# A change to a kernel

A Trainium2 kernel in raw Bass. Each change is traced through the code before it is run; then its result is given, and at the end why.

## The inputs

From the reference program:

~~~python
D_MODEL = 1024
BATCH = 1
SEQ = 512
DEPTH = 2
N_A = DEPTH // 2
N_B = DEPTH - N_A
D_FF = 2816
NORM_EPS = 1e-6
RW_HEAD_DIM = 64
RW_HEADS = D_MODEL // RW_HEAD_DIM
LORA_DECAY = 64
LORA_ICLR = 64
LORA_GATE = 160
RW_GN_EPS = 64e-5
NSA_HEADS = 16
NSA_GROUPS = 4
HEADS_PER_GROUP = NSA_HEADS // NSA_GROUPS
HEAD_DIM = D_MODEL // NSA_HEADS
L_CMP = 32
D_CMP = 16
L_SEL = 64
N_SEL = 16
WINDOW = 512
CMP_HIDDEN = 256
Q_BLK = 32
ROPE_THETA = 10000.0
FORCE_SCORE = 1e6
NEG_INF = -1e30
kernel_name = 'rwkv7_nsa_yoco_macaron'
~~~

The reference program's inputs, by name, type and shape:

~~~text
x: float32 [1, 512, 1024]
norm_ffn1: float32 [2, 1024]
ffn1_w_gate: float32 [2, 1024, 2816]
ffn1_w_up: float32 [2, 1024, 2816]
ffn1_w_down: float32 [2, 2816, 1024]
norm_mix: float32 [2, 1024]
norm_ffn2: float32 [2, 1024]
ffn2_w_gate: float32 [2, 1024, 2816]
ffn2_w_up: float32 [2, 1024, 2816]
ffn2_w_down: float32 [2, 2816, 1024]
rw_mu: float32 [1, 6, 1024]
rw_w_rkv: float32 [1, 3, 1024, 1024]
rw_w0: float32 [1, 1024]
rw_w_lora_a: float32 [1, 1024, 64]
rw_w_lora_b: float32 [1, 64, 1024]
rw_a0: float32 [1, 1024]
rw_a_lora_a: float32 [1, 1024, 64]
rw_a_lora_b: float32 [1, 64, 1024]
rw_g_lora_a: float32 [1, 1024, 160]
rw_g_lora_b: float32 [1, 160, 1024]
rw_k_k: float32 [1, 1024]
rw_k_a: float32 [1, 1024]
rw_r_k: float32 [1, 16, 64]
rw_gn_w: float32 [1, 1024]
rw_gn_b: float32 [1, 1024]
rw_w_o: float32 [1, 1024, 1024]
kv_norm: float32 [1024]
kv_w: float32 [1024, 1536]
kv_k_norm: float32 [3, 64]
cmp_pos_k: float32 [32, 64]
cmp_k_w1: float32 [2048, 256]
cmp_k_w2: float32 [256, 64]
cmp_pos_v: float32 [32, 64]
cmp_v_w1: float32 [2048, 256]
cmp_v_w2: float32 [256, 64]
nsa_w_q: float32 [1, 1024, 1072]
nsa_q_norm: float32 [1, 64]
nsa_w_o: float32 [1, 1024, 1024]
~~~

## The kernel

This version passes the check below. Parts that the changes do not touch are left out, as marked.

~~~python
from contextlib import ExitStack
import numpy as np
import concourse.bass as bass
from concourse import mybir
ALU = mybir.AluOpType
ACT = mybir.ActivationFunctionType
AX = mybir.AxisListType
F32 = mybir.dt.float32
F32R = mybir.dt.float32r
P = 128
T = 512
D = 1024
ND = D // P
F = 2816
NF = F // P
KMAX = 8
# ... lines 17 to 25 left out
        self.nc, self.ins, self.consts = nc, ins, consts
        sb = lambda name, shape, dt=F32: ctx.enter_context(nc.sbuf_tensor(name, shape, dt))
        self.x = sb("x_res", [P, ND, T])
        self.ones = sb("ones", [P, P])
        self.head_ones = sb("head_ones", [P, P])
        self.ident = sb("ident", [P, P])
        self.eps = sb("eps", [P, 2])
        self.row, n = {}, 0
# ... lines 34 to 49 left out
    core.whi = sb("w_hi", [P, SLOTS, KMAX, P], F32R)
    core.wlo = sb("w_lo", [P, SLOTS, KMAX, P], F32R)
def open_stage(core, ctx, tag, names):
    nc = core.nc
    s = {n: nc.alloc_semaphore(f"{n}_{tag}") for n in names}
    sb = lambda name, shape, dt=F32: ctx.enter_context(nc.sbuf_tensor(f"{name}_{tag}", shape, dt))
    ps = lambda name, shape: ctx.enter_context(nc.psum_tensor(f"{name}_{tag}", shape, F32))
# ... lines 57 to 70 left out
def done(unit):
    return unit + (SLOTS + 1)
# ... lines 73 to 78 left out
def load_unit(sp, s, core, slot, count, source, cols=None):
# ... lines 80 to 82 left out
def split_unit(dve, s, core, slot, rounds, count, k, m=P, cols=None):
# ... lines 84 to 92 left out
    nc.vector.tensor_tensor(lo, raw, fp(hi), ALU.subtract).then_inc(s["w_ready"], 1)
def three_passes(core, out, slot, k, hi, lo, first, last):
    nc = core.nc
    whi, wlo = core.whi[:, slot, k], core.wlo[:, slot, k]
    nc.tensor.matmul(out, whi, hi, start=first, stop=False)
    nc.tensor.matmul(out, whi, lo, start=False, stop=False)
    return nc.tensor.matmul(out, wlo, hi, start=False, stop=last)
NORM_SEMS = ["h_hi", "h_lo", "ms_mm", "ms", "rstd", "sq_0", "sq_sum_0"]
def square_tiles(core, act, s, x_done=None, sq="sq", sq_sum="sq_sum"):
# ... lines 102 to 107 left out
def sum_squares(core, pool, s, sq="sq", sq_sum="sq_sum"):
# ... lines 109 to 112 left out
        before = core.sq_sum[:] if d else core.zero[:, 0:1].to_broadcast([P, T])
# ... lines 114 to 116 left out
    def __init__(self, core, s, sb, p_ms, gain, first=False):
        self.first = first
        self.core, self.s, self.gain, self.p_ms = core, s, gain, p_ms
# ... lines 120 to 124 left out
        core, s = self.core, self.s
        A = core.nc.scalar.activation
# ... lines 127 to 152 left out
def ffn(core, tag, x_gain, w_gate, w_up, w_down, ahead):
# ... lines 154 to 158 left out
    with ExitStack() as ctx:
        s, sb, ps = open_stage(core, ctx, tag, FFN_SEMS)
# ... lines 161 to 164 left out
        ahi = sb("ahi", [P, KMAX, T], F32R)
        alo = sb("alo", [P, KMAX, T], F32R)
        p_gate = ps("p_gate", [P, 2, T])
        p_up = ps("p_up", [P, 2, T])
        p_down = ps("p_down", [P, 2, T])
# ... lines 170 to 172 left out
        def _(sp):
            unit = 0
            for f0, nf in groups:
                skip = 1 if f0 == 0 else 0
                with sp.Fori(0, nf // 2 - skip) as i:
                    for j in range(4):
                        w = gate if j % 2 == 0 else up
                        src = w[:, :, bass.ds(2 * P * i + (f0 + 2 * skip + j // 2) * P, P)]
                        load_unit(sp, s, core, j, 4 * i + (unit + 4 * skip + j), src)
                unit += 2 * nf
                with sp.Fori(0, ND // 4) as i:
                    for j in range(4):
                        src = down[:, f0:f0 + nf, bass.ds(4 * P * i + j * P, P)]
# ... lines 186 to 191 left out
            dve.sem_inc(s["w_ready"], SLOTS)
            dve.sem_inc(s["gu_free"], 2)
            dve.sem_inc(s["x_done"], 2)
# ... lines 195 to 224 left out
        def _(pe):
            pe.sem_inc(s["w_free"], SLOTS)
            if not norm.first:
                norm.tensor(pe)
            unit, ftile, dtile = 0, 0, 0
            for f0, nf in groups:
# ... lines 231 to 243 left out
                if f0 == 0:
                    gate_up(0, True)
                    with pe.Fori(0, nf // 2 - 1) as i:
                        gate_up(i + 1, False)
                else:
                    with pe.Fori(0, nf // 2) as i:
# ... lines 250 to 265 stand in the diff
        def _(act):
            act.sem_inc(s["silu"], 1)
            norm.scalar(act)
            ftile = 0
            for f0, nf in groups:
# ... lines 271 to 280 left out
            square_tiles(core, act, s, ("x_done", 2 + (len(groups) - 1) * ND + 1))
# ... lines 282 to 284 left out
            pool.sem_inc(s["a_lo"], 1)
# ... lines 286 to 303 left out
MAIN = ("r", "k", "v")
MIX_SEMS = ["raw0", "raw1", "raw2", "raw3", "w_free", "w_hi", "w_ready", "rstd", "h", "ms_mm", "ms",
            "dx", "mix32", "mix_hi", "mix_lo", "out", "st0", "st1", "st2", "st3", "ready", "pad"]
def mix_project(core, tag, rkv, lora):
# ... lines 308 to 311 left out
    first, n = {}, 0
    for name, _, units in PASSES:
        first[name] = n
# ... lines 315 to 320 left out
    def cols(name, m):
        return slice(P - m, P) if name == "la" else slice(0, m)
    with ExitStack() as ctx:
        s, sb, ps = open_stage(core, ctx, tag, MIX_SEMS)
# ... lines 325 to 364 left out
            dve.sem_inc(s["w_ready"], SLOTS)
# ... lines 366 to 400 left out
        def _(act):
# ... lines 402 to 405 left out
            def round_tile(name, m, slot, d):
                act.wait_ge(s["mix32"], m + 1)
                act.wait_ge(s["ready"], 1)
                dst = mhi[:, buf[name], d] if isinstance(d, int) else flat(mhi[:, buf[name], one(d)])
# ... lines 410 to 412 left out
            for name, _, n in PASSES:
                def step(unit, slot, rounds, e, j):
# ... lines 415 to 418 left out
                    if name in MAIN:
# ... lines 420 to 424 left out
                        dst = rkv[MAIN.index(name)].rearrange("(e p) t -> e p t", p=P)[one(e)].rearrange("a p t -> p (a t)")
# ... lines 426 to 436 left out
        def _(pool):
# ... lines 438 to 440 left out
            def low_tile(name, m, slot, d):
                pool.wait_ge(s["mix_hi"], m + 5)
                pool.wait_ge(s["ready"], 1)
                if isinstance(d, int):
                    dst, hi = mlo[:, buf[name], d], fp(mhi[:, buf[name], d])
                else:
                    dst, hi = flat(mlo[:, buf[name], one(d)]), flat(fp(mhi[:, buf[name], one(d)]))
# ... lines 448 to 457 left out
        def _(pe):
            pe.sem_inc(s["w_free"], SLOTS)
            nc.tensor.matmul(p_ms[:], core.ones[:], core.sq_sum[:], start=True, stop=True).then_inc(s["ms_mm"], 1)
            for name, _, n in PASSES:
                if name in complete:
                    pe.wait_ge(s["mix_lo"], complete[name] + 4)
                def step(unit, slot, rounds, e, j):
# ... lines 465 to 471 left out
                    mm.then_inc(s["w_free"], 1)
                units_of(pe, name, step)
    close_stage(core, s)
PAIR_EVENTS = {
# ... lines 476 to 485 stand in the diff
NC_ = T // C
NT = T // P
KAPPA = float(np.exp(-0.5))
# ... lines 489 to 491 left out
def recurrence(core, tag, rkv, lora, yhi, ylo):
    nc, ins = core.nc, core.ins
    with ExitStack() as ctx:
        s, sb, ps = open_stage(core, ctx, tag, list(PAIR_EVENTS) + ["ready", "consts", "pv", "zeroed"])
        def at(eng, p, name, k):
            eng.wait_ge(s[name], p * PAIR_EVENTS[name] + k)
        def plain(eng):
            eng.sem_inc(s["ready"], 1)
        def steps(eng, prepare, step, finish):
# ... lines 501 to 503 left out
            with eng.Fori(0, ND // 2 - 1) as i:
                step(2 * i + 1, 1, False, False)
                step(2 * i + 2, 0, False, False)
            step(ND - 1, 1, False, True)
            for part in range(FINISH_PARTS):
# ... lines 509 to 517 stand in the diff
        pv = sb("pv", [P, ND, 8])
        cur = slots("cur", [P, 8])
        r, k, v = row("r"), row("k"), row("v")
# ... lines 521 to 527 left out
        sqk, kk0, kf, a1 = (row(n) for n in ("sqk", "kk0", "kf", "a1"))
        inv, kp = sqk, kf
        kk, beta = kk0, a1
        rk = core.sq_sum
# ... lines 532 to 558 stand in the diff
                if not first:
                    at(sp, p - 1, "bon", 1)
                    at(sp, p - 1, "tilde", 4)
                    at(sp, p - 1, "pk", 4)
                    at(sp, p - 1, "sqk", 1)
                for c, dst in enumerate((r, k, v)):
                    src = rkv[c].rearrange("(e p) t -> e p t", p=P)[one(p)].rearrange("a p t -> p (a t)")
# ... lines 566 to 570 left out
                cols = bass.ds(p * P, P)
# ... lines 572 to 582 left out
        def _(pe):
            def prepare(p, slot, part):
# ... lines 585 to 604 left out
                if part == 3:
                    at(pe, p, "rk", 1)
                    at(pe, p, "gsb", 1)
                    nc.tensor.matmul(bank[:, 5], core.head_ones[:], rk[:], start=True, stop=True).then_inc(s["bsum"], 1)
                if part >= 4:
# ... lines 610 to 624 stand in the diff
                    at(pe, p, "sqy", 1)
                    nc.tensor.matmul(bank[:, 6], core.head_ones[:], sqy[:], start=True, stop=True).then_inc(s["var"], 1)
# ... lines 627 to 675 stand in the diff
                    if not last and level < 4:
# ... lines 677 to 719 stand in the diff
                        at(pe, p, "z", 1)
                    else:
                        at(pe, p, "state", c - 1)
                    plain(pe)
                    for h in range(2):
                        hp = slice(C * h, C * h + C)
                        state = zq[hp, 0] if c == 1 else st[hp, c]
# ... lines 727 to 737 stand in the diff
                        at(pe, p, "state", 2 * t)
                    plain(pe)
                    for c in (2 * t, 2 * t + 1):
                        for h in range(2):
# ... lines 742 to 749 stand in the diff
                        within(c // 2)
                    chain(c)
                    if c % 2 == 1:
                        before(c // 2)
                        if not last:
                            prepare(p + 1, 1 - slot, 4 + c // 2)
                within(NT - 1)
                before(NT - 1).then_inc(s["y_mm"], 1)
            steps(pe, prepare, step, finish)
        @block.scalar
        def _(act):
            A = nc.scalar.activation
            def prepare(p, slot, part):
# ... lines 763 to 778 left out
                if part == 2:
                    at(act, p, "ce", 1)
                    A(eex[:], ce[:], ACT.Exp, scale=-KAPPA).then_inc(s["eex"], 1)
                    A(ep[:], cc[:], ACT.Exp, scale=-KAPPA).then_inc(s["ep"], 1)
                    A(em[:], cc[:], ACT.Exp, scale=KAPPA).then_inc(s["em"], 1)
                    at(act, p, "qsum", 1)
                    A(q[slot][:], qs[:], ACT.Exp, scale=-KAPPA).then_inc(s["q"], 1)
                    at(act, p, "vturn", 1)
# ... lines 787 to 804 stand in the diff
                    at(act, p, "var", 1)
                    A(rs[:], bank[:, 6], ACT.Ln, scale=1.0 / C, bias=core.eps[:, 1:2]).then_inc(s["lny"], 1)
                    at(act, p, "lny", 1)
                    A(rs[:], rs[:], ACT.Exp, scale=-0.5).then_inc(s["rs"], 1)
                if part == 2:
                    at(act, p, "yn", 3)
                    plain(act)
                    A(flat(yhi[:, one(p)]), yn[:], ACT.Copy).then_inc(s["yhi"], 1)
            def step(p, slot, first, last):
# ... lines 814 to 818 left out
                for part in range(PARTS):
                    if part == 1 and not first:
                        finish(p - 1, 1 - slot, 2)
                    if part == 4:
                        for h in range(2):
                            at(act, p, "au_mm", h + 1)
                            A(au[h][:].rearrange("p t c -> p (t c)"), bank[:, 6 + h], ACT.Copy).then_inc(s["au"], 1)
                    if not last:
                        prepare(p + 1, 1 - slot, part)
            steps(act, prepare, step, finish)
        @block.gpsimd
# ... lines 830 to 836 stand in the diff
                    at(pool, p, "cur", 1)
                    at(pool, p, "loaded", 48)
                    plain(pool)
                    G.tensor_scalar(kk0[:], k[:], c[:, KK:KK + 1], None, ALU.mult).then_inc(s["pk"], 1)
# ... lines 841 to 845 left out
                    G.tensor_tensor(kp[:], k[:], kf[:], ALU.mult).then_inc(s["pk"], 1)
                if part == 1:
                    at(pool, p, "pk", 3)
                    at(pool, p, "inv", 1)
# ... lines 850 to 881 stand in the diff
                    if part == 0 and not first:
                        finish(p - 1, 1 - slot, 2)
            steps(pool, prepare, step, finish)
            pool.wait_ge(s["pair"], ND + 1)
        @block.vector
        def _(dve):
            V = nc.vector
            TT = V.tensor_tensor
# ... lines 890 to 896 left out
                V.tensor_scalar(pv[:, :, c], core.vec(name), a, None, ALU.mult)
            V.tensor_scalar(pv[:, :, OKA], core.vec("rw_k_a"), -0.5, 1.0, ALU.mult, ALU.add).then_inc(s["pv"], 1)
# ... lines 899 to 905 stand in the diff
                    plain(dve)
                    V.tensor_copy(c[:], pv[:, one(p)].rearrange("p a c -> p (a c)")).then_inc(s["cur"], 1)
# ... lines 908 to 933 left out
                    TT(ar[slot][:, :, 1], tiles(r[:]), tiles(ep[:]), ALU.mult).then_inc(s["tilde"], 1)
# ... lines 935 to 940 left out
            def finish(p, slot, part):
                c = cur[slot]
                if part == 0:
                    at(dve, p, "mean", 1)
                    V.scalar_tensor_tensor(out=dev[:], in0=bank[:, 6], scalar=-1.0 / C, in1=ysb[:], op0=ALU.mult,
                                           op1=ALU.add).then_inc(s["dev"], 1)
                if part == 2:
                    at(dve, p, "rs", 1)
                    V.scalar_tensor_tensor(out=yn[:], in0=dev[:], scalar=c[:, GNW:GNW + 1], in1=rs[:], op0=ALU.mult,
                                           op1=ALU.mult).then_inc(s["yn"], 1)
                    at(dve, p, "yn", 1)
                    V.scalar_tensor_tensor(out=yn[:], in0=yn[:], scalar=c[:, GNB:GNB + 1], in1=bon[slot][:], op0=ALU.add,
                                           op1=ALU.add).then_inc(s["yn"], 1)
                    at(dve, p, "yn", 2)
                    TT(yn[:], yn[:], gsb[slot][:], ALU.mult).then_inc(s["yn"], 1)
# ... lines 956 to 976 stand in the diff
                        prepare(p + 1, 1 - slot, level)
# ... lines 978 to 996 stand in the diff
                    V.scalar_tensor_tensor(out=st[:, c + 1], in0=bank[:, 4, c * C:(c + 1) * C], scalar=q[slot][:, c:c + 1],
                                           in1=zq[:, c], op0=ALU.mult, op1=ALU.add).then_inc(s["state"], 1)
            steps(dve, prepare, step, finish)
# ... lines 1000 to 1005 left out
        s, sb, ps = open_stage(core, ctx, tag, ADD_SEMS)
# ... lines 1007 to 1017 left out
            dve.sem_inc(s["w_ready"], SLOTS)
            dve.sem_inc(s["x_done"], 2)
# ... lines 1020 to 1023 left out
                nc.vector.tensor_tensor(core.x[:, u], core.x[:, u], p_out[:, u % 2], ALU.add).then_inc(s["x_done"], 1)
# ... lines 1025 to 1028 left out
            pe.sem_inc(s["w_free"], SLOTS)
# ... lines 1030 to 1038 left out
            square_tiles(core, act, s, ("x_done", 3))
# ... lines 1040 to 1043 left out
G = 4
KIND = G * C
N_CMP = (T - 32) // 16 + 1
CMP_LEN, CMP_STRIDE, CMP_HIDDEN = 32, 16, 256
# ... lines 1048 to 1054 left out
        self.core, self.s, self.w, self.units, self.gains, self.scale = core, s, weights.rearrange("(k p) e -> p k e", p=P), units, gains, scale
# ... lines 1056 to 1062 left out
        self.xt = sb("xt", [P, 4, T])
# ... lines 1064 to 1066 left out
        self.tok = sb("tok", [P, max(1, len(self.turned)), T])
# ... lines 1068 to 1074 left out
        return sum(len(unit[3]) for unit in self.units if unit[0] != "plain")
    def sync(self, sp):
        core, s = self.core, self.s
# ... lines 1078 to 1080 left out
        at = 0
# ... lines 1082 to 1089 left out
        core, s, V = self.core, self.s, self.core.nc.vector
        U = len(self.units)
        dve.sem_inc(s["w_ready"], SLOTS)
# ... lines 1093 to 1115 left out
                V.tensor_tensor(self.xt[0:m, u % 4], self.p_out[0:m, u % 4], self.norm.rstd[0:m], ALU.mult).then_inc(s["xt"], 1)
# ... lines 1117 to 1126 left out
        core, s, T_ = self.core, self.s, self.core.nc.tensor
        U = len(self.units)
        pe.sem_inc(s["w_free"], SLOTS)
# ... lines 1130 to 1167 left out
        core, s, A = self.core, self.s, self.core.nc.scalar.activation
# ... lines 1169 to 1202 left out
    def finish(self, act):
        act.wait_ge(self.s["early"], 16 * sum(unit[0] == "plain" for unit in self.units))
        act.wait_ge(self.s["stored"], 16 * self.stores())
# ... lines 1206 to 1218 left out
        s, sb, ps = open_stage(core, ctx, tag, HEADS_SEMS)
# ... lines 1220 to 1244 left out
        what, half = u * P // KIND, u % (KIND // P)
# ... lines 1246 to 1253 left out
        s, sb, ps = open_stage(core, ctx, "kv", HEADS_SEMS + [
            "tok", "pos", "w1", "w2", "blk", "h1", "gelu", "c2", "sqc", "c_ss", "c_ln", "c_rs", "pos_turned", "pos_copied",
            "kc", "vc", "cout", "c_gain"])
# ... lines 1257 to 1259 left out
        tok = [fp(t[:])[:, 0:G] for t in (heads.norm.hi, heads.norm.lo)]
# ... lines 1261 to 1360 left out
        for pair in range(2):
# ... lines 1362 to 1369 left out
STEPS = attention_steps()
# ... lines 1371 to 1378 left out
def attention(core, tag, q_plain, q_rot, gate_logits, k_rot, v_tok, k_cmp, v_cmp, yhi, ylo):
# ... lines 1380 to 1383 left out
    with ExitStack() as ctx:
        s, sb, ps = open_stage(core, ctx, tag, list(ATTENTION_EVENTS) + ["in0", "in1", "cmp_in0", "cmp_in1", "v_in0", "v_in1", "gl", "consts", "sig", "gt", "gates", "ready",
                                               "split", "rounded"])
        def at(eng, i, name, u):
            kinds = ATTENTION_EVENTS[name]
            whole, u = divmod(u, U)
            count = sum(st[0] in kinds for st in STEPS[:u + 1]) + whole * per_body[name]
            eng.wait_ge(s[name], i * per_body[name] + (per_body[name] + count))
# ... lines 1392 to 1410 left out
        nmax, sums = sb("nmax", [P, 2, NT]), sb("sums", [P, 4, NT])
# ... lines 1412 to 1415 left out
        bank = ps("bank", [P, 8, T])
# ... lines 1417 to 1588 left out
        def _(dve):
            V = nc.vector
# ... lines 1591 to 1677 left out
        s, sb, ps = open_stage(core, ctx, "setup", ["const", "rows", "x", "turned", "copied", "filled"])
        nt = T // P
        tok = sb("tok", [P, nt, D])
# ... lines 1681 to 1733 left out
def finish(core, out):
    nc = core.nc
    with ExitStack() as ctx:
        s, sb, ps = open_stage(core, ctx, "finish", ["turned", "copied", "out"])
        nt = T // P
        tok = sb("tok", [P, nt, D])
        turn = ps("turn", [P, 4, T])
        block = ctx.enter_context(nc.Block())
        steps = [(t, q) for t in range(nt) for q in range(2)]
        @block.tensor
        def _(pe):
            for n, (t, q) in enumerate(steps):
                if n >= 4:
                    pe.wait_ge(s["copied"], n - 3)
                for j in range(4):
                    mm = nc.tensor.transpose(turn[:, n % 4, j * P:(j + 1) * P],
                                             core.x[:, 4 * q + j, t * P:(t + 1) * P], core.ident[:])
                mm.then_inc(s["turned"], 1)
        @block.scalar
        def _(act):
            for n, (t, q) in enumerate(steps):
                act.wait_ge(s["turned"], n + 1)
                nc.scalar.activation(tok[:, t, q * T:(q + 1) * T], turn[:, n % 4], ACT.Copy).then_inc(s["copied"], 1)
        @block.sync
        def _(sp):
            dst = out.rearrange("b (t p) d -> t p (b d)", p=P)
            for t in range(nt):
                sp.wait_ge(s["copied"], 2 * t + 2)
                sp.dma_start(dst[t], tok[:, t]).then_inc(s["out"], 16)
            sp.wait_ge(s["out"], 16 * nt)
def program(nc, ins, consts, out):
    with ExitStack() as ctx:
        core = Core(nc, ctx, ins, consts)
# ... lines 1767 to 1773 left out
        with ExitStack() as mixing:
            hold = lambda name, shape, dt=F32: mixing.enter_context(nc.sbuf_tensor(name, shape, dt))
            lora = {n: hold(f"lora_{n}", [P, c, T]) for n, c in (("wa", 1), ("lg", 2))}
            mix_project(core, "mix", rkv, lora)
            yhi, ylo = hold("y_hi", [P, ND, T], F32R), hold("y_lo", [P, ND, T], F32R)
# ... lines 1779 to 1786 left out
        with ExitStack() as mixing:
            hold = lambda name, shape, dt=F32: mixing.enter_context(nc.sbuf_tensor(name, shape, dt))
# ... lines 1789 to 1791 left out
            yhi, ylo = hold("o_hi", [P, ND, T], F32R), hold("o_lo", [P, ND, T], F32R)
            attention(core, "att", q_plain, q_rot, gate_logits, shared["k_rot"], shared["v_tok"], shared["k_cmp"], shared["v_cmp"], yhi, ylo)
            project_add(core, "nwo", yhi, ylo, ins["nsa_w_o"][0], ffn_first_units(*weights(2, 1)))
        half_ffn(2, 1, [])
        finish(core, out)
# ... lines 1797 to 1809 stand in the diff
    rate = (10000.0 ** (-np.arange(half) / half)).astype(np.float32)
    angle = (np.arange(T, dtype=np.float32)[None, :] * rate[:, None]).astype(np.float64)
    t, n = np.arange(T).reshape(NT, P).T[:, :, None], np.arange(N_CMP)[None, None, :]
    tables["c_causal"] = np.where(b > a, -1e30, 0.0)
# ... lines 1814 to 1836 left out
~~~

## The check

Each version is built for the chip and then run in the instruction-level simulator with its race detector on. The run must end, and the outputs must be finite and agree with the reference within bounds. A version can fail by a data race, a semaphore race, a deadlock, NaN or inf, wrong values, a read of memory that it has not written, or a refusal by the build. The simulator fills memory that was never written with NaN and refuses most reads of bytes that still belong to an earlier tile.

## Change 1, to the kernel above

~~~diff
--- before.py
+++ after.py
@@ -250,16 +250,21 @@
                         gate_up(i, False)
                 unit += 2 * nf
                 ftile += nf
-                with pe.Fori(0, ND // 4) as i:
-                    for j in range(4):
-                        out = p_down[:, j % 2]
-                        pe.wait_ge(s["w_ready"], done(4 * i + (unit + j)))
-                        pe.wait_ge(s["x_done"], 4 * i + (dtile + j + 1))
-                        for k in range(nf):
-                            if j == 0:
-                                pe.wait_ge(s["a_lo"], f0 + k + 2)
-                            mm = three_passes(core, out, j, k, ahi[:, k], alo[:, k], k == 0, k == nf - 1)
-                        mm.then_inc(s["w_free"], 1)
+                for d in range(2):
+                    pe.wait_ge(s["w_ready"], done(unit + d))
+                    pe.wait_ge(s["x_done"], dtile + d + 1)
+                for k in range(nf):
+                    pe.wait_ge(s["a_lo"], f0 + k + 2)
+                    for d in range(2):
+                        mm = three_passes(core, p_down[:, d], d, k, ahi[:, k], alo[:, k], k == 0, k == nf - 1)
+                        if k == nf - 1:
+                            mm.then_inc(s["w_free"], 1)
+                for d in range(2, ND):
+                    pe.wait_ge(s["w_ready"], done(unit + d))
+                    pe.wait_ge(s["x_done"], dtile + d + 1)
+                    for k in range(nf):
+                        mm = three_passes(core, p_down[:, d % 2], d % 4, k, ahi[:, k], alo[:, k], k == 0, k == nf - 1)
+                    mm.then_inc(s["w_free"], 1)
                 unit += ND
                 dtile += ND
         @block.scalar
@@ -476,10 +481,10 @@
     "loaded": 16 * 3, "lora_w": 16 * 4, "cur": 1, "zp": 1, "ap": 1, "tw": 1, "ta": 1, "sqk": 1, "ssk": 1, "clip": 1, "lnk": 1,
     "inv": 1, "sg": 1, "cum": 1, "ctr": 1, "qsum": 1, "cc": 1, "ce": 1, "eex": 1, "ep": 1, "em": 1, "q": 1, "pk": 6,
     "tilde": 4, "rk": 1, "bsum": 1, "bon": 1, "gp": 1, "gsb": 1, "vturn": 1, "vtok": 1, "turn": 3, "tok": 3,
-    "score": 6, "bl": 4, "kl": 4, "nm": 2, "x_init": 6, "lakv": 1, "aw": 1, "g_mm": 10, "g": 10,
+    "score": 3, "bl": 2, "kl": 2, "nm": 2, "x_init": 6, "lakv": 1, "aw": 1, "g_mm": 10, "g": 10,
     "x_mm": 10, "x": 10, "au_mm": 2, "au": 2, "rp_mm": 1, "rp": 1, "f_mm": 1, "f": 1, "z_mm": 1, "z": 1,
     "chain": 6, "state": 6, "y_mm": 1, "ysb": 1, "mean": 1, "dev": 1, "sqy": 1, "var": 1, "lny": 1, "rs": 1,
-    "yn": 3, "yhi": 1, "pair": 1, "pad": 4, "xv": 8, "spread": 4, "ublk": 2,
+    "yn": 3, "yhi": 1, "pair": 1,
 }
 PARTS, FINISH_PARTS = 7, 3
 C = 64
@@ -509,9 +514,9 @@
                 finish(ND - 1, 1, part)
         row = lambda name: sb(name, [P, T])
         slots = lambda name, shape: [sb(f"{name}{n}", shape) for n in range(2)]
-        masks = sb("masks", [P, 2, P])
-        merge = sb("merge", [P, 5, P])
-        first_level = sb("first", [P, 2, P])
+        masks = sb("masks", [P, 2, C])
+        merge = sb("merge", [P, 5, C])
+        first_level = sb("first", [P, 2, C])
         i64 = sb("i64", [P, C])
         resets = row("resets")
         half_log = sb("half_log", [P, 1])
@@ -532,27 +537,28 @@
         bon, gsb = slots("bon", [P, T]), slots("gsb", [P, T])
         ar = slots("ar", [P, NT, 2, P])
         bt, kt = row("bt"), row("kt")
-        bz = [sb(f"bz{h}", [P, T]) for h in range(2)]
-        kz = [sb(f"kz{h}", [P, T]) for h in range(2)]
         vtok, btok, ktok = (slots(n, [P, NT, P]) for n in ("vtok", "btok", "ktok"))
         aw = slots("aw", [P, NT, 2, P])
-        bl = [sb(f"bl{h}", [P, NT, 2, P]) for h in range(2)]
-        kl = [sb(f"kl{h}", [P, NT, 2, P]) for h in range(2)]
-        x = [sb(f"x{h}", [P, NT, P]) for h in range(2)]
-        xt = [sb(f"xt{h}", [P, NT, P]) for h in range(2)]
-        g = [sb(f"g{h}", [P, NT, P]) for h in range(2)]
-        au = g
+        bl = [sb(f"bl{h}", [P, NT, 2, C]) for h in range(2)]
+        kl = [sb(f"kl{h}", [P, NT, 2, C]) for h in range(2)]
+        xx = [sb(f"xx{h}", [P, 2, NT, C]) for h in range(2)]
+        x, xt = [t[:, 0] for t in xx], [t[:, 1] for t in xx]
+        g = [sb(f"g{h}", [P, NT, C]) for h in range(2)]
+        au = [sb(f"au{h}", [P, NT, P]) for h in range(2)]
         rp, ft, zq, st = row("rp"), sb("ft", [P, NC_, C]), sb("zq", [P, NC_, C]), sb("st", [P, NC_, C])
-        bblk, vblk, ublk = (sb(n, [P, NT, 2, 2, C]) for n in ("bblk", "vblk", "ublk"))
         ysb, rs = core.sq[:, 0], core.sq[:, 1]
         dev, sqy, yn = ysb, rs, ysb
         bank = ps("bank", [P, 8, T])
         block = ctx.enter_context(nc.Block())
         def tiles(view):
             return view.rearrange("p (t c) -> p t c", t=NT)
-        def by_chunks(view):
-            return view.rearrange("p t (a c) -> p t a c", a=1).to_broadcast([P, NT, 2, C])
-        chunks = core.head_ones[:].rearrange("p (o a c) -> p o a c", o=1, a=2).to_broadcast([P, NT, 2, C])
+        def half(b):
+            return slice(C * b, C * b + C)
+        def by_parity(view):
+            return view.rearrange("p (t b c) -> p b t c", b=2, c=C)
+        def parity_banks(banks, cols):
+            return bank[:, banks, cols].rearrange("p b (t c) -> p b t c", c=C)
+        quarters = [(b, h) for b in range(2) for h in range(2)]
         @block.sync
         def _(sp):
             def load(p, first):
@@ -610,15 +616,15 @@
                     n = part - 4
                     src = (ar[slot][:, :, 0], tiles(bt[:]), tiles(kt[:]))[n]
                     at(pe, p, "tilde", 4)
-                    if n == 2:
-                        at(pe, p, "tok", 1)
+                    if n:
+                        at(pe, p, "tok", n)
                     for t in range(NT):
-                        mm = nc.tensor.transpose(bank[:, 7 - n % 2, t * P:(t + 1) * P], src[:, t], core.ident[:])
+                        mm = nc.tensor.transpose(bank[:, 6, t * P:(t + 1) * P], src[:, t], core.ident[:])
                     mm.then_inc(s["turn"], 1)
             def finish(p, slot, part):
                 if part == 0:
                     if not (isinstance(p, int) and p == ND - 1):
-                        at(pe, p + 1, "tok", 2)
+                        at(pe, p + 1, "tok", 3)
                     at(pe, p, "ysb", 1)
                     nc.tensor.matmul(bank[:, 6], core.head_ones[:], ysb[:], start=True, stop=True).then_inc(s["mean"], 1)
                 if part == 1:
@@ -627,49 +633,54 @@
             def step(p, slot, first, last):
                 A, V_, B_, K_ = ar[slot], vtok[slot], btok[slot], ktok[slot]
                 at(pe, p, "tilde", 4)
-                at(pe, p, "pad", 4)
                 if first:
                     at(pe, p, "vtok", 1)
                     at(pe, p, "bon", 1)
-                for h in range(2):
-                    for n, rhs in enumerate((bz, kz)):
-                        if h == 1:
-                            at(pe, p, "bl" if n == 0 else "kl", 2)
-                        for t in range(NT):
-                            out = bank[:, 2 * n + t // 2, (t % 2) * 2 * P:(t % 2 + 1) * 2 * P]
-                            mm = nc.tensor.matmul(out, rhs[h][:, t * P:(t + 1) * P], A[:, t].rearrange("p a c -> p (a c)"),
+                plain(pe)
+                for n, left in enumerate((bt, kt)):
+                    for t in range(NT):
+                        for b, h in quarters:
+                            cs = slice(t * P + C * b, t * P + C * b + C)
+                            mm = nc.tensor.matmul(bank[half(b), 2 * n + h, t * P:(t + 1) * P], left[half(h), cs], A[half(h), t, :, half(b)],
                                                   start=True, stop=True)
-                        mm.then_inc(s["score"], 1)
-                        if n == 0 and not first:
-                            finish(p - 1, 1 - slot, h)
-                    if h == 1:
-                        at(pe, p, "tok", 3)
+                    mm.then_inc(s["score"], 1)
+                    if n == 0 and not first:
+                        finish(p - 1, 1 - slot, 0)
+                for t in range(NT):
+                    for b, h in quarters:
+                        cs = slice(t * P + C * b, t * P + C * b + C)
+                        mm = nc.tensor.matmul(bank[half(b), 4 if h == 0 else 7, t * C:(t + 1) * C], A[half(h), t, 0, half(b)],
+                                              bt[half(h), cs], start=True, stop=True)
+                mm.then_inc(s["score"], 1)
+                if not first:
+                    finish(p - 1, 1 - slot, 1)
+                def lak_v():
+                    at(pe, p, "kl", 2)
+                    plain(pe)
                     for t in range(NT):
-                        mm = nc.tensor.matmul(bank[:, 4 if h == 0 else 7, t * P:(t + 1) * P], A[:, t, 0],
-                                              bz[h][:, t * P:(t + 1) * P], start=True, stop=True)
-                    mm.then_inc(s["score"], 1)
-                def lak_v():
-                    at(pe, p, "kl", 4)
-                    for h in range(2):
-                        for t in range(NT):
-                            mm = nc.tensor.matmul(bank[:, 5, (t * 2 + h) * C:(t * 2 + h + 1) * C], kl[h][:, t, 0],
-                                                  V_[:, t, C * h:C * h + C], start=True, stop=True)
+                        for h in range(2):
+                            for b in range(2):
+                                mm = nc.tensor.matmul(bank[half(b), 5, (t * 2 + h) * C:(t * 2 + h + 1) * C], kl[h][half(b), t, 0],
+                                                      V_[half(b), t, half(h)], start=True, stop=True)
                     mm.then_inc(s["lakv"], 1)
                 for level in range(len(LEVELS)):
                     over = level == len(LEVELS) - 1
                     for h in range(2):
                         if level == 0:
                             at(pe, p, "x_init", 3 * h + 3)
-                            at(pe, p, "nm", h + 1)
-                            at(pe, p, "bl", 4)
+                            at(pe, p, "nm", 2)
+                            at(pe, p, "bl", 2)
                             if h == 0:
-                                at(pe, p, "tok", 2)
+                                at(pe, p, "tok", 3)
                             if h == 0 and not first:
                                 at(pe, p - 1, "lny", 1)
                         else:
-                            at(pe, p, "xv", 2 * (level - 1) + h + 1)
+                            at(pe, p, "x", 2 * (level - 1) + h + 1)
+                        plain(pe)
                         for t in range(NT):
-                            mm = nc.tensor.matmul(bank[:, 6 + h, t * P:(t + 1) * P], bl[h][:, t, 0], x[h][:, t], start=True, stop=True)
+                            for b in range(2):
+                                mm = nc.tensor.matmul(bank[half(b), 6 + h, t * C:(t + 1) * C], bl[h][half(b), t, 0], x[h][half(b), t],
+                                                      start=True, stop=True)
                         mm.then_inc(s["g_mm"], 1)
                         if level == 0 and h == 0:
                             lak_v()
@@ -677,43 +688,48 @@
                         prepare(p + 1, 1 - slot, level)
                     for h in range(2):
                         at(pe, p, "g", 2 * level + h + 1)
+                        plain(pe)
                         for t in range(NT):
-                            cs = slice(t * P, (t + 1) * P)
-                            mm = nc.tensor.matmul(bank[:, 2 * h + 1, cs], g[h][:, t], xt[h][:, t], start=True, stop=True)
-                            if not over:
-                                mm = nc.tensor.matmul(bank[:, 2 * h, cs], xt[h][:, t], g[h][:, t], start=True, stop=True)
+                            for b in range(2):
+                                mm = nc.tensor.matmul(bank[half(b), 2 * h, (NT + t) * C:(NT + t + 1) * C], g[h][half(b), t], xt[h][half(b), t],
+                                                      start=True, stop=True)
+                            for b in range(0 if not over else 2, 2):
+                                mm = nc.tensor.matmul(bank[half(b), 2 * h, t * C:(t + 1) * C], xt[h][half(b), t], g[h][half(b), t],
+                                                      start=True, stop=True)
                         mm.then_inc(s["x_mm"], 1)
                 at(pe, p, "aw", 1)
                 for h in range(2):
                     at(pe, p, "x", 8 + h + 1)
+                    plain(pe)
                     for t in range(NT):
-                        mm = nc.tensor.matmul(bank[:, 6 + h, t * P:(t + 1) * P], xt[h][:, t], aw[slot][:, t, h], start=True, stop=True)
+                        for b in range(2):
+                            mm = nc.tensor.matmul(bank[half(b), 6 + h, t * P:(t + 1) * P], xt[h][half(b), t], aw[slot][half(b), t, h],
+                                                  start=True, stop=True)
                     mm.then_inc(s["au_mm"], 1)
-                at(pe, p, "spread", 4)
                 at(pe, p, "au", 2)
+                plain(pe)
                 for t in range(NT):
-                    for h in range(2):
-                        mm = nc.tensor.matmul(bank[C * h:C * h + C, 0, t * P:(t + 1) * P], au[h][:, t, 0:C], bl[h][:, t, 1],
+                    for b, h in quarters:
+                        mm = nc.tensor.matmul(bank[half(h), b, t * C:(t + 1) * C], au[h][half(b), t, 0:C], bl[h][half(b), t, 1],
                                               start=True, stop=True)
                 mm.then_inc(s["rp_mm"], 1)
                 for t in range(NT):
-                    for h in range(2):
-                        mm = nc.tensor.matmul(bank[C * h:C * h + C, 1, t * P:(t + 1) * P], au[h][:, t, 0:C],
-                                              bblk[:, t, h].rearrange("p a c -> p (a c)"), start=True, stop=True)
+                    for b, h in quarters:
+                        mm = nc.tensor.matmul(bank[half(h), b, (NT + t) * C:(NT + t + 1) * C], au[h][half(b), t, 0:C], B_[half(b), t, half(h)],
+                                              start=True, stop=True)
                 mm.then_inc(s["f_mm"], 1)
-                at(pe, p, "ublk", 2)
                 for t in range(NT):
-                    outs = [bank[C * h:C * h + C, 2, t * P:(t + 1) * P] for h in range(2)]
-                    for h in range(2):
-                        nc.tensor.matmul(outs[h], K_[:, t, C * h:C * h + C], vblk[:, t, h].rearrange("p a c -> p (a c)"),
-                                         start=True, stop=False)
-                    for h in range(2):
-                        mm = nc.tensor.matmul(outs[h], B_[:, t, C * h:C * h + C], ublk[:, t, h].rearrange("p a c -> p (a c)"),
+                    cs = slice(t * C, (t + 1) * C)
+                    for b, h in quarters:
+                        nc.tensor.matmul(bank[half(h), 2 + b, cs], K_[half(b), t, half(h)], V_[half(b), t, half(h)], start=True, stop=False)
+                    for b, h in quarters:
+                        mm = nc.tensor.matmul(bank[half(h), 2 + b, cs], B_[half(b), t, half(h)], au[h][half(b), t, C:P],
                                               start=False, stop=True)
                 mm.then_inc(s["z_mm"], 1)
                 if not last:
                     at(pe, p + 1, "vtok", 1)
                     at(pe, p + 1, "bon", 1)
+                    plain(pe)
                 def chain(c):
                     at(pe, p, "f", 1)
                     if c == 1:
@@ -727,11 +743,12 @@
                         mm = nc.tensor.matmul(bank[hp, 4, c * C:(c + 1) * C], ft[hp, c], state, start=True, stop=True)
                     mm.then_inc(s["chain"], 1)
                 def within(t):
-                    outs = [bank[C * h:C * h + C, 5, t * P:(t + 1) * P] for h in range(2)]
-                    for h in range(2):
-                        nc.tensor.matmul(outs[h], V_[:, t, C * h:C * h + C], kl[h][:, t, 1], start=True, stop=False)
-                    for h in range(2):
-                        nc.tensor.matmul(outs[h], au[h][:, t, C:P], bl[h][:, t, 1], start=False, stop=False)
+                    cs = slice(t * C, (t + 1) * C)
+                    for b, h in quarters:
+                        nc.tensor.matmul(bank[half(h), 5 + 2 * b, cs], V_[half(b), t, half(h)], kl[h][half(b), t, 1], start=True, stop=False)
+                    for b, h in quarters:
+                        nc.tensor.matmul(bank[half(h), 5 + 2 * b, cs], au[h][half(b), t, C:P], bl[h][half(b), t, 1],
+                                         start=False, stop=(t + b == 0))
                 def before(t):
                     at(pe, p, "rp", 1)
                     if t:
@@ -742,8 +759,8 @@
                             hp = slice(C * h, C * h + C)
                             if c:
                                 state = zq[hp, 0] if c == 1 else st[hp, c]
-                                mm = nc.tensor.matmul(bank[hp, 5, c * C:(c + 1) * C], state, rp[hp, c * C:(c + 1) * C],
-                                                      start=False, stop=(c % 2 == 1))
+                                mm = nc.tensor.matmul(bank[hp, 5 + 2 * (c % 2), t * C:(t + 1) * C], state, rp[hp, c * C:(c + 1) * C],
+                                                      start=False, stop=True)
                     return mm
                 for c in range(1, NC_ - 1):
                     if c % 2 == 1:
@@ -787,18 +804,18 @@
                     A(vtok[slot][:].rearrange("p t c -> p (t c)"), bank[:, 4], ACT.Copy).then_inc(s["vtok"], 1)
                 if part == 4:
                     at(act, p, "turn", 1)
-                    A(aw[slot][:, :, :, 0:C], bank[:, 7].rearrange("p (t h c) -> p t h c", t=NT, h=2), ACT.Copy).then_inc(s["tok"], 1)
+                    A(aw[slot][:, :, :, 0:C], bank[:, 6].rearrange("p (t h c) -> p t h c", t=NT, h=2), ACT.Copy).then_inc(s["tok"], 1)
                 if part == 5:
                     at(act, p, "turn", 2)
                     A(btok[slot][:].rearrange("p t c -> p (t c)"), bank[:, 6], ACT.Copy).then_inc(s["tok"], 1)
                 if part == 6:
                     at(act, p, "turn", 3)
-                    A(ktok[slot][:].rearrange("p t c -> p (t c)"), bank[:, 7], ACT.Copy).then_inc(s["tok"], 1)
+                    A(ktok[slot][:].rearrange("p t c -> p (t c)"), bank[:, 6], ACT.Copy).then_inc(s["tok"], 1)
             def finish(p, slot, part):
                 if part == 0:
                     at(act, p, "y_mm", 1)
                     at(act, p, "pair", 1)
-                    A(ysb[:], bank[:, 5], ACT.Copy).then_inc(s["ysb"], 1)
+                    A(by_parity(ysb), parity_banks(slice(5, 8, 2), slice(0, NT * C)), ACT.Copy).then_inc(s["ysb"], 1)
                     at(act, p, "dev", 1)
                     A(sqy[:], dev[:], ACT.Square).then_inc(s["sqy"], 1)
                 if part == 1:
@@ -830,7 +847,7 @@
         def _(pool):
             G = nc.gpsimd
             pool.sem_inc(s["pair"], 1)
-            eye = core.ident[:].rearrange("p (a c) -> p a c", a=1).to_broadcast([P, NT, P])
+            eye = i64[:].rearrange("p (a c) -> p a c", a=1).to_broadcast([P, NT, C])
             def prepare(p, slot, part):
                 c = cur[slot]
                 if part == 0:
@@ -850,32 +867,22 @@
                     G.tensor_tensor(kk[:], kk0[:], inv[:], ALU.mult).then_inc(s["pk"], 1)
                     at(pool, p, "pk", 5)
                     G.tensor_tensor(beta[:], kk[:], a1[:], ALU.mult).then_inc(s["pk"], 1)
-                if part == 3:
-                    at(pool, p, "tilde", 4)
-                    plain(pool)
-                    for src, dst in ((bt, bz), (kt, kz)):
-                        for h in range(2):
-                            G.tensor_scalar(dst[h][:], src[:], core.head_ones[:, C * h:C * h + 1], None, ALU.mult).then_inc(s["pad"], 1)
             def finish(p, slot, part):
                 if part == 2:
                     at(pool, p, "yhi", 1)
                     plain(pool)
                     G.tensor_tensor(flat(ylo[:, one(p)]), yn[:], flat(fp(yhi[:, one(p)])), ALU.subtract).then_inc(s["pair"], 1)
             def step(p, slot, first, last):
+                if first:
+                    pool.wait_ge(s["consts"], 64)
                 for h in range(2):
-                    m = first_level[:, 1:2].to_broadcast([P, NT, P])
-                    at(pool, p, "bl", 2 * h + 2)
-                    G.tensor_tensor(xt[h][:], bl[h][:, :, 0], m, ALU.mult).then_inc(s["x_init"], 1)
+                    m = first_level[:, 1:2].to_broadcast([P, NT, C])
+                    at(pool, p, "bl", h + 1)
+                    G.tensor_tensor(xt[h], bl[h][:, :, 0], m, ALU.mult).then_inc(s["x_init"], 1)
                     at(pool, p, "x_init", 3 * h + 1)
-                    G.tensor_tensor(xt[h][:], xt[h][:], eye, ALU.add).then_inc(s["x_init"], 1)
+                    G.tensor_tensor(xt[h], xt[h], eye, ALU.add).then_inc(s["x_init"], 1)
                     at(pool, p, "nm", h + 1)
-                    G.tensor_tensor(x[h][:], x[h][:], eye, ALU.add).then_inc(s["x_init"], 1)
-                at(pool, p, "vtok", 1)
-                at(pool, p, "tok", 2)
-                plain(pool)
-                for src, dst in ((vtok[slot], vblk), (btok[slot], bblk)):
-                    for h in range(2):
-                        G.tensor_tensor(dst[:, :, h], by_chunks(src[:, :, C * h:C * h + C]), chunks, ALU.mult).then_inc(s["spread"], 1)
+                    G.tensor_tensor(x[h], x[h], eye, ALU.add).then_inc(s["x_init"], 1)
                 for part in range(PARTS):
                     if not last:
                         prepare(p + 1, 1 - slot, part)
@@ -899,7 +906,7 @@
             dve.wait_ge(s["pv"], 2)
             by_chunk = lambda view: view.rearrange("p (c t) -> p c t", t=C)
             spread = lambda view: view.rearrange("p (c a) -> p c a", a=1).to_broadcast([P, NC_, C])
-            two_masks = masks[:].rearrange("p a c -> p (a c)").rearrange("p (o n) -> p o n", o=1).to_broadcast([P, 2, 2 * P])
+            two_masks = masks[:].rearrange("p a c -> p (a c)").rearrange("p (o n) -> p o n", o=1).to_broadcast([P, NT, P])
             def prepare(p, slot, part):
                 c = cur[slot]
                 if part == 0:
@@ -956,21 +963,20 @@
             def step(p, slot, first, last):
                 if first:
                     dve.wait_ge(s["consts"], 64)
+                for n, dst, name in ((0, bl, "bl"), (1, kl, "kl")):
+                    at(dve, p, "score", n + 1)
+                    for h in range(2):
+                        TT(dst[h][:].rearrange("p t a c -> p t (a c)"), tiles(bank[:, 2 * n + h]), two_masks, ALU.mult).then_inc(s[name], 1)
+                    if n == 0 and not first:
+                        finish(p - 1, 1 - slot, 0)
+                at(dve, p, "score", 3)
                 for h in range(2):
-                    for n, dst, name in ((0, bl[h], "bl"), (1, kl[h], "kl")):
-                        at(dve, p, "score", 3 * h + n + 1)
-                        for half in range(2):
-                            TT(dst[:, 2 * half:2 * half + 2].rearrange("p t a c -> p t (a c)"),
-                               bank[:, 2 * n + half].rearrange("p (t n) -> p t n", t=2), two_masks, ALU.mult).then_inc(s[name], 1)
-                        if h == 0 and n == 0 and not first:
-                            finish(p - 1, 1 - slot, 0)
-                    at(dve, p, "score", 3 * h + 3)
-                    TT(x[h][:], tiles(bank[:, 4 if h == 0 else 7]), first_level[:, 0:1].to_broadcast([P, NT, P]), ALU.mult).then_inc(s["nm"], 1)
+                    TT(x[h], tiles(bank[:, 4 if h == 0 else 7, 0:NT * C]), first_level[:, 0:1].to_broadcast([P, NT, C]), ALU.mult).then_inc(s["nm"], 1)
                 for level in range(len(LEVELS)):
                     over = level == len(LEVELS) - 1
                     for h in range(2):
                         at(dve, p, "g_mm", 2 * level + h + 1)
-                        TT(g[h][:], tiles(bank[:, 6 + h]), merge[:, level:level + 1].to_broadcast([P, NT, P]), ALU.mult).then_inc(s["g"], 1)
+                        TT(g[h][:], tiles(bank[:, 6 + h, 0:NT * C]), merge[:, level:level + 1].to_broadcast([P, NT, C]), ALU.mult).then_inc(s["g"], 1)
                     if level == 0 and not first:
                         finish(p - 1, 1 - slot, 2)
                     if not last:
@@ -978,19 +984,20 @@
                     for h in range(2):
                         at(dve, p, "x_mm", 2 * level + h + 1)
                         if not over:
-                            TT(x[h][:], tiles(bank[:, 2 * h]), x[h][:], ALU.add).then_inc(s["xv"], 1)
-                        TT(xt[h][:], tiles(bank[:, 2 * h + 1]), xt[h][:], ALU.add).then_inc(s["x"], 1)
-                for h in range(2):
-                    at(dve, p, "au", h + 1)
-                    TT(ublk[:, :, h], by_chunks(au[h][:, :, C:P]), chunks, ALU.mult).then_inc(s["ublk"], 1)
+                            both = xx[h][:].rearrange("p a t c -> p (a t c)")
+                            TT(both, bank[:, 2 * h], both, ALU.add).then_inc(s["x"], 1)
+                        else:
+                            TT(xt[h], tiles(bank[:, 2 * h, NT * C:]), xt[h], ALU.add).then_inc(s["x"], 1)
+                at(dve, p, "f_mm", 1)
+                TT(ft[:].rearrange("p (t b) c -> p b t c", b=2), parity_banks(slice(0, 2), slice(NT * C, T)),
+                   i64[:].rearrange("p (o u c) -> p o u c", o=1, u=1).to_broadcast([P, 2, NT, C]), ALU.add).then_inc(s["f"], 1)
                 at(dve, p, "rp_mm", 1)
-                TT(tiles(rp[:]), tiles(bank[:, 0]), ar[slot][:, :, 1], ALU.add).then_inc(s["rp"], 1)
-                at(dve, p, "f_mm", 1)
-                TT(ft[:], by_chunk(bank[:, 1]), i64[:].rearrange("p (o c) -> p o c", o=1).to_broadcast([P, NC_, C]),
-                   ALU.add).then_inc(s["f"], 1)
+                TT(by_parity(rp[:]), parity_banks(slice(0, 2), slice(0, NT * C)), ar[slot][:, :, 1].rearrange("p t (b c) -> p b t c", b=2),
+                   ALU.add).then_inc(s["rp"], 1)
                 at(dve, p, "z_mm", 1)
                 at(dve, p, "q", 1)
-                TT(zq[:], by_chunk(bank[:, 2]), spread(q[slot][:]), ALU.mult).then_inc(s["z"], 1)
+                TT(zq[:].rearrange("p (t b) c -> p b t c", b=2), parity_banks(slice(2, 4), slice(0, NT * C)),
+                   q[slot][:].rearrange("p (t b a) -> p b t a", b=2, a=1).to_broadcast([P, 2, NT, C]), ALU.mult).then_inc(s["z"], 1)
                 at(dve, p, "z", 1)
                 for c in range(1, NC_ - 1):
                     at(dve, p, "chain", c)
@@ -1797,13 +1804,14 @@
 def constants():
     head = np.kron(np.eye(2), np.ones((64, 64)))
     a, b = np.arange(P)[:, None], np.arange(P)[None, :]
-    same = a // C == b // C
-    between = lambda n: (a // (2 * n) == b // (2 * n)) & ((a // n) % 2 == 1) & ((b // n) % 2 == 0)
+    row, col = a % C, np.arange(C)[None, :]
+    between = lambda n: (row // (2 * n) == col // (2 * n)) & ((row // n) % 2 == 1) & ((col // n) % 2 == 0)
+    above = (row // 2 == col // 2) & (row % 2 == 0) & (col % 2 == 1)
     tables = {
         "c_ident": np.eye(P), "c_head_ones": head,
-        "c_masks": np.stack([same & (a < b), same & (a <= b)], 1),
+        "c_masks": np.stack([row < col, row <= col], 1),
         "c_merge": np.stack([between(n) for n in LEVELS], 1),
-        "c_first": np.stack([between(1), between(1).T], 1),
+        "c_first": np.stack([between(1), above], 1),
         "c_i64": a % C == np.arange(C)[None, :],
     }
     half = C // 2
~~~

### Trace

1. The hunks in order.
- `ffn`, PE: down tiles 0 and 1 share one k loop (`p_down` banks 0 and 1, slots 0 and 1); tiles 2..7 are unrolled.
- `PAIR_EVENTS`: `score` 3, `bl`/`kl` 2; `pad`, `xv`, `spread`, `ublk` go.
- Tables and buffers: masks 64 wide, `xx`, `g` narrower, separate `au`; `bz`, `kz`, `bblk`, `vblk`, `ublk` go.
- PE `prepare`/`finish`: turns all in bank 6, waits `tok` n and `tok` 3.
- PE `step`: every product is split into 64-row halves, with new banks.
- ACT: turns from bank 6, `ysb` from banks 5 and 7.
- Pool: 64-wide eye, padding and spreading removed, `consts` wait added.
- DVE: new evacuations, `f` before `rp`.
- `constants`: tables 64 wide.

2. FFN counts. For d=0 the waits are `done(unit)` and `x_done` ≥ dtile+1; for d=1, `done(unit+1)` and dtile+2; for d=7, dtile+8. The old j and i give the same numbers. `w_free` rises once at k=nf-1 for d=0, then d=1, then each later tile: eight in all, in unit order. `unit` is a multiple of 4, since `2 * nf` with even nf is, so slot d%4 matches the old j. The two open accumulations are in separate 2 KiB banks, so one `start` does not clear the other's bits.

3. Can the joint wait for unit+1 starve? DVE would have to split unit+1 before it adds tile 0 into x. Those DVE lines are left out. The two preset `x_done` increments and two `p_down` banks are consistent with a lag, but this stays a residual risk. `a_lo` is awaited for every k in the pair loop, so d≥2 needs no further wait.

4. Scores. n=0, t=0, quarter (b,h): lhsT `bt[half(h), cs]` is 64x64, rhs `A[half(h), t, :, half(b)]` is 64 x (2x64), output `bank[half(b), h, 0:128]`. n=1 uses banks 2 and 3; the third set uses 4 and 7, 64 columns each. Rows half(h) always meet a bank chosen by h, so two row tiles do not share a bank here. DVE multiplies `tiles(bank[:, 2n+h])` by the (a c) masks `row < col`, `row <= col`: token rows and token columns inside one chunk, as the old block diagonal had.

5. Bank reuse at the start of a step. Banks 0..3 held f, rp and z; chain(1) waited `f` and `z`, `before` waited `rp`. Bank 4 was read up to `state` 6, and `before(3)` waits 6. Bank 7 now holds y: does the third score overwrite it? PE `finish(p-1, ..., 0)` stands before it and waits `ysb`, whose ACT copy reads banks 5 and 7. That closes it. `mean` in bank 6 waits `tok` 3, the last turn copy.

6. Removed pad: who protects `bt` and `kt` now? PE reads them directly for scores. DVE rewrites them in `prepare(p+1, ...)`, after its own `at(dve, p, "score", 3)`; earlier turns on PE complete before those matmuls. Pool lost a wait on `tilde` 4 before rewriting `kk0`; it still waits `loaded` 48, and SP loads only after `tilde` 4 of p-1. Both are ordered.

7. Inverse, level 0. PE waits `x_init` 3 then 6, `nm` 2, `bl` 2, `tok` 3, `lny`. Bank 6 is free after `lny`, bank 7 after `nm` 2. x_mm puts `g^T xt` at columns 256+64t and `xt^T g` at 64t of bank 2h; `xx` is [x, xt], so one add fits both. Bank 0 was released by `bl` 2, bank 2 by `kl` 2 in `lak_v`. Level 1 waits `x` 1 and 2; level 4 waits 7 and 8; the final wait is 9 and 10. Increments are 2x5=10, matching the event. The last level writes and adds only 256..511.

8. Pool `xt[h]` is written after `bl` h+1, which follows a score that PE issued after all earlier `xt` reads. Its eye is `i64`, covered by `pool.wait_ge(s["consts"], 64)`. `above` equals row even, col odd in the same pair, the transpose of `between(1)`. `eye`, masks and merges agree for rows 0..63 and 64..127 through `a % C`.

9. au, rp, f, z. au goes to bank 6+h, rows and output half(b). It has its own buffer, whose old readers precede `au_mm` on PE. rp goes to bank b columns 0..255, f to 256..511 of the same banks. DVE waits `f_mm` first, so it reads neither bank while PE still writes f there. z uses banks 2+b: each quarter starts in a distinct bank and half, then accumulates at once; the next t's start clears only finished groups. The views `(t b)` restore chunk order 2t+b for `ft`, `rp`, `zq` and `q`.

10. y. within(0): banks 5 and 7, halves h, start then add. c=0 stops there; c=1 stops in before(0), t=0, bank 7 columns 0..63. within(1) starts only after before(0), so cleared bits harm nothing. Turns for p+1 stay in bank 6, freed by `au` 2, with `tok` 1 and 2 between them. within(0) may write bank 5 because `bon` of p+1 was awaited. ACT's last copy maps bank 5+2b, column 64t to time 128t+64b, which is right.

11. Row tiles in y: within (b=1, h=0) uses rows 64..127 into bank 7 half 0; before(0), c=1, h=0 uses rows 0..63 into the same bank and half. chain(1) stands between, but no semaphore certainly proves the earlier write done. The Trainium skill's PSUM page says different row tiles in one bank and quadrant can collide. Its TensorE page says matmuls start and end in program order, so the sum order holds; temporal overlap in the bank is the open point. Elsewhere a bank is shared by row tiles only in different quadrants (lak_v, g, x, au, chain).

12. Legality: starts at partitions 0 and 64, outputs within one bank, at most three free dimensions, one PSUM input per DVE operation. The buffers shrink overall. Names `half`, `by_parity` and `quarters` exist before use; no printed line still uses the removed events.

13. Weighing: values, counts and evacuations agree. The riskiest new access is bank 7 holding y beside the next pair's score, closed by `at(pe, p, "ysb", 1)` in `finish`. The row-tile overlap of step 11 and the unseen DVE order of step 3 are possible rather than shown failures. The forecast is a pass, with a bank conflict as the main alternative.

Verdict before the run: it passes the check (chance of passing: 73 in 100).

### Result

The version failed with a data race.

~~~text
PsumBankConflict: PSUM bank conflict (core 0): PE WRITE(bank_rec) and the earlier PE WRITE(bank_rec) both use PSUM bank 7, partitions 0-31, and nothing orders them: the earlier instruction is PE instruction #2699 and engine PE is only synchronized with PE instructions through #2692. PSUM collision: two Tensor Engine matmuls from different row tiles (stationary operands at SBUF partitions 64 and 0, tiling mode 64x64) write the same PSUM bank quadrant (partitions 0-63 and 0-63) without ordering. The PE array runs different row tiles of one tiling mode concurrently; on trn2 this is NRT error 1004 (PSUM_COLLISION) at 4 or more fp32 columns per matmul and silently wrong sums at 1-2 columns.
Prior Instruction I-5028 :  PE Matmult out=[dt.float32@bank_rec_set+3584:[[4096, 64], [1, 64]]] in=[dt.float32@bl0_rec_set+32832:[[512, 64], [1, 64]], dt.float32@au0_rec_set+32832:[[512, 64], [1, 64]]] start_tensor_calc=False stop_tensor_calc=False tile_size=(64, 64) tile_position=(64, 0) 
Current Instruction I-5037 :  PE Matmult out=[dt.float32@bank_rec_set+3584:[[4096, 64], [1, 64]]] in=[dt.float32@rp_rec_set+64:[[512, 64], [1, 64]], dt.float32@zq_rec_set:[[512, 64], [1, 64]]] start_tensor_calc=False stop_tensor_calc=True tile_size=(64, 64) tile_position=(0, 0) 
~~~

## Trying a fix

Step 11 found it: #2699 is likely the `au` product of `within(0)` (b=1, h=0, row tile 64), the current write `before(0)` (c=1, row tile 0), both in bank 7, partitions 0-63. Bank 5 mirrors it at h=1; `before(t)` to `within(t + 1)` repeats both.

~~~diff
--- before.py
+++ after.py
@@ -485,5 +485,5 @@
     "x_mm": 10, "x": 10, "au_mm": 2, "au": 2, "rp_mm": 1, "rp": 1, "f_mm": 1, "f": 1, "z_mm": 1, "z": 1,
     "chain": 6, "state": 6, "y_mm": 1, "ysb": 1, "mean": 1, "dev": 1, "sqy": 1, "var": 1, "lny": 1, "rs": 1,
-    "yn": 3, "yhi": 1, "pair": 1,
+    "yn": 3, "yhi": 1, "pair": 1, "y_part": 7,
 }
 PARTS, FINISH_PARTS = 7, 3
@@ -744,12 +744,17 @@
                     mm.then_inc(s["chain"], 1)
                 def within(t):
+                    if t:
+                        at(pe, p, "y_part", 2 * t)
+                        plain(pe)
                     cs = slice(t * C, (t + 1) * C)
                     for b, h in quarters:
                         nc.tensor.matmul(bank[half(h), 5 + 2 * b, cs], V_[half(b), t, half(h)], kl[h][half(b), t, 1], start=True, stop=False)
                     for b, h in quarters:
-                        nc.tensor.matmul(bank[half(h), 5 + 2 * b, cs], au[h][half(b), t, C:P], bl[h][half(b), t, 1],
-                                         start=False, stop=(t + b == 0))
+                        mm = nc.tensor.matmul(bank[half(h), 5 + 2 * b, cs], au[h][half(b), t, C:P], bl[h][half(b), t, 1],
+                                              start=False, stop=(t + b == 0))
+                    mm.then_inc(s["y_part"], 1)
                 def before(t):
                     at(pe, p, "rp", 1)
+                    at(pe, p, "y_part", 2 * t + 1)
                     if t:
                         at(pe, p, "state", 2 * t)
@@ -768,5 +773,5 @@
                     chain(c)
                     if c % 2 == 1:
-                        before(c // 2)
+                        before(c // 2).then_inc(s["y_part"], 1)
                         if not last:
                             prepare(p + 1, 1 - slot, 4 + c // 2)
~~~

Each `within(t)` and each `before(t)` except the last raises `y_part`, 4 + 3 = 7 per pair. `before(t)` waits 2t+1 and `within(t)` waits 2t, so every change of row tile in banks 5 and 7 has a completed predecessor. All awaited increments are issued earlier on PE, so no deadlock arises. `ysb` orders the last part. Later pairs were not reached and could still hide a fault. Chance of passing: 84 in 100.

The patched version passed the check.

The patched version was not run on a chip. The operands in the message settle the pair: `bl0` and `au0` start at partition 64 (32832 = 64 * 512 + 64), `rp` and `zq` at partition 0, and both outputs start at column 0 of bank 7 (3584 = 7 * 512). The patch cures the fault and keeps the change, giving up overlap between `within` and `before` in both directions. The two directions were not tested apart. The account given before the run is too wide on bank 5: `if c:` skips c=0, so the mirror starts at `before(1)`, and only bank 7 is at stake from `before(0)` to `within(1)`.

## Why change 1 failed

The deciding rule, from the message and the Trainium skill's PSUM page, is that different row tiles of one tiling mode may not write one bank and quadrant unordered. Before the change, `within` contracted all 128 partitions, so its products were likely not row tiles of the 64x64 mode. These writes have 64 columns, above the limit of 4 for error 1004, so a chip would likely be harmed too (not run).

The trace in hindsight. Step 11 named the exact pair and the rule, then let it go: it set program-order start and end against the collision and called overlap "the open point". In-order completion does not exclude overlap; the Trainium skill's TensorE page describes row tiles running concurrently, about 4 ns apart. Counting what the waits prove would have settled it: `f`, `z` and `rp` cover only matmuls issued before `within(0)`, and the `state` wait is skipped at t=0.

Its claim that elsewhere row tiles share a bank only in different quadrants is also false. In bank 5, `within` with b=0, h=1 uses rows 0-63, while `before` with even c from 2 on, h=1, uses rows 64-127, both into half 1. Step 10's "within(1) starts only after before(0)" is issue order, with the same gap; the patched version makes it a wait. Step 13 should have ranked the overlap as certain to be refused.

To carry over. When matmuls from different row tiles of one tiling mode write one PSUM bank and quadrant, whether or not they accumulate, list the operand start partitions of each writer. Between writers from different row tiles, look for a wait that proves the earlier write complete; program order on TensorE does not suffice.
